# A change to a kernel

A Trainium2 kernel in raw Bass. Each change is traced through the code before it is run; then its result is given, and at the end why.

## The inputs

From the reference program:

~~~python
D_MODEL = 1024
BATCH = 1
SEQ = 1024
DEPTH = 1
RWKV_HEADS = 8
RWKV_HEAD_DIM = 64
RWKV_DIM = RWKV_HEADS * RWKV_HEAD_DIM
DECAY_LORA = 64
ICLR_LORA = 64
GATE_LORA = 128
RWKV_GN_EPS = 64e-5
FOX_HEADS = 8
FOX_HEAD_DIM = 64
FOX_DIM = FOX_HEADS * FOX_HEAD_DIM
Q_BLOCK = 128
SSM_HEADS = 16
SSM_HEAD_DIM = 64
SSM_DIM = SSM_HEADS * SSM_HEAD_DIM
SSM_GROUPS = 2
SSM_STATE = 128
CONV_WIDTH = 4
SSD_CHUNK = 128
SSM_CONV_DIM = SSM_DIM + 2 * SSM_GROUPS * SSM_STATE
NORM_EPS = 1e-5
N_BRANCHES = 3
RWKV_COLS = 3 * RWKV_DIM + DECAY_LORA + ICLR_LORA + GATE_LORA
FOX_COLS = 3 * FOX_DIM + FOX_HEADS
SSM_COLS = SSM_DIM + SSM_CONV_DIM + SSM_HEADS
GATE_COLS = N_BRANCHES * D_MODEL
OFF_FOX = RWKV_COLS
OFF_SSM = OFF_FOX + FOX_COLS
OFF_GATE = OFF_SSM + SSM_COLS
IN_COLS = OFF_GATE + GATE_COLS
N_EXPERTS = 32
N_EXPERT_GROUPS = 4
EXPERTS_PER_GROUP = N_EXPERTS // N_EXPERT_GROUPS
TOP_K = 2
D_EXPERT = 512
DISPATCH_BLOCK = 128
DEEPNORM_ALPHA = (2 * DEPTH) ** 0.25
~~~

The reference program's inputs, by name, type and shape:

~~~text
x: float32 [1, 1024, 1024]
w_in: float32 [1, 1024, 8984]
rwkv_mu: float32 [1, 1792]
rwkv_w0: float32 [1, 512]
rwkv_w_up: float32 [1, 64, 512]
rwkv_a0: float32 [1, 512]
rwkv_a_up: float32 [1, 64, 512]
rwkv_g_up: float32 [1, 128, 512]
rwkv_k_k: float32 [1, 512]
rwkv_k_a: float32 [1, 512]
rwkv_r_k: float32 [1, 512]
rwkv_gn_g: float32 [1, 512]
rwkv_gn_b: float32 [1, 512]
fox_f_bias: float32 [1, 8]
ssm_conv_w: float32 [1, 4, 1536]
ssm_conv_b: float32 [1, 1536]
ssm_dt_bias: float32 [1, 16]
ssm_a_log: float32 [1, 16]
ssm_d: float32 [1, 16]
ssm_norm_g: float32 [1, 1024]
gate_bias: float32 [1, 3, 1024]
w_br_rwkv: float32 [1, 512, 1024]
w_br_fox: float32 [1, 512, 1024]
w_br_ssm: float32 [1, 1024, 1024]
w_out: float32 [1, 1024, 1024]
ln1_g: float32 [1, 1024]
ln1_b: float32 [1, 1024]
router_w: float32 [1024, 32]
router_bias: float32 [32]
exp_w_gate: float32 [1, 32, 1024, 512]
exp_w_up: float32 [1, 32, 1024, 512]
exp_w_down: float32 [1, 32, 512, 1024]
ln2_g: float32 [1, 1024]
ln2_b: float32 [1, 1024]
~~~

## The kernel

This version passes the check below. Parts that the changes do not touch are left out, as marked.

~~~python
from contextlib import ExitStack
import numpy as np
import concourse.bass as bass
from concourse import mybir
F32 = mybir.dt.float32
F32R = mybir.dt.float32r
BF16 = mybir.dt.bfloat16
I32 = mybir.dt.int32
U32 = mybir.dt.uint32
ALU = mybir.AluOpType
ACT = mybir.ActivationFunctionType
AX = mybir.AxisListType
P = 128
D = 1024
T = 1024
KD = D // P
NT = T // P
HALF = 512
RH, HD = 8, 64
RT = RH * HD // P
FH = 8
SH, SG, SN = 16, 2, 128
ST = SH * HD // P
NCONV = 12
TAPS = 4
E, EG, EPG = 32, 4, 8
DE = 512
# ... lines 28 to 40 left out
GATES_IN_SI = [3 * KD - 2, 3 * KD - 1]
GATES_IN_RI, GATES_IN_RC, GATE_IN_FA, GATE_IN_RO = [KD + 5, KD + 6], [KD + 7], KD + 4, KD + 3
# ... lines 43 to 78 left out
    def __init__(self, eng, sem, per_round=0):
        self.eng, self.sem, self.n, self.base, self.per_round = eng, sem, 0, 0, per_round
# ... lines 81 to 89 left out
class Space:
# ... lines 91 to 102 left out
    def sb(self, name, shape, dt=F32):
        return self.ctx.enter_context(self.nc.sbuf_tensor(f"{self.stage}_sb_{name}", shape, dt))
    def ps(self, name, shape, dt=F32):
        return self.ctx.enter_context(self.nc.psum_tensor(f"{self.stage}_ps_{name}", shape, dt))
    def sem(self, name):
        self.sems.append(self.nc.alloc_semaphore(f"{self.stage}_{name}"))
        return self.sems[-1]
# ... lines 110 to 126 left out
def project_parts(nc, out, w, x, halves=(0, 1)):
    for half in halves:
        at = slice(half * HALF, (half + 1) * HALF)
        for k in range(KD):
            last = times(nc, out[:, half, :], (w[0][:, k, :], w[1][:, k, :]), (x[0][:, k, at], x[1][:, k, at]), k == 0,
                         k == KD - 1)
    return last
def split(eng, high, low, full, rounded, count, done, stood):
    eng.sem_inc(stood, 1)
    eng.tensor_copy(high, full).then_inc(rounded, 1)
    wait_apart(eng, rounded, count, stood)
    eng.tensor_tensor(low, full, high, ALU.subtract).then_inc(done, 1)
# ... lines 139 to 141 left out
        self.high, self.low = [k.next_high, s.sb("w_high", [P, KD, P], F32R)], [k.next_low, s.sb("w_low", [P, KD, P], F32R)]
        self.loaded, self.rounded, self.ready, self.stood = (s.sem(n) for n in (
            "w_loaded", "w_rounded", "w_ready", "w_stood"))
# ... lines 145 to 165 left out
        self.high, self.low = [k.next_high, s.sb("w_high", [P, KD, P], F32R)], [k.next_low, s.sb("w_low", [P, KD, P], F32R)]
        self.loaded, self.rounded, self.ready, self.stood = (s.sem(n) for n in (
            "w_loaded", "w_rounded", "w_ready", "w_stood"))
# ... lines 169 to 193 left out
        self.high, self.low = ([t[:, b * self.HK:(b + 1) * self.HK, :] for b in range(2)] for t in (k.next_high, k.next_low))
        self.loaded, self.rounded, self.ready, self.stood = (s.sem(n) for n in (
            "w_loaded", "w_rounded", "w_ready", "w_stood"))
# ... lines 197 to 211 left out
def rwkv_inputs(nc, k):
    with Space(nc, "ri") as s:
# ... lines 214 to 246 left out
        first_rounded, first_ready = s.sem("first_rounded"), s.sem("first_ready")
# ... lines 248 to 726 left out
def rwkv_chunks(nc, k):
    with Space(nc, "rc") as s:
# ... lines 729 to 752 left out
        zeroed, stood, s_summed = [s.sem(f"zeroed{b}") for b in range(2)], s.sem("stood"), s.sem("s_summed")
        def rows(m, at):
            return slice(2 * m * BLK + at * BLK, 2 * m * BLK + at * BLK + BLK)
        def side(n):
# ... lines 757 to 772 left out
        with s.block() as block:
            @block.sync
            def _(sp):
                def step(front, back):
                    if front is None:
                        return
                    c, b, early = front
# ... lines 780 to 805 left out
            def _(pe):
                mm = nc.tensor.matmul
                def fill(c, lo, hi):
                    first = isinstance(c, int) and c == 0
# ... lines 810 to 821 left out
                def products(front, back, n):
                    c, b, early = front
# ... lines 824 to 836 left out
                def level(front, n):
                    c, b, early = front
# ... lines 839 to 871 left out
                def through(back, n):
                    c, b, first = back
# ... lines 874 to 939 left out
            def _(dve):
# ... lines 941 to 946 left out
                def step(front, back):
                    if front is not None:
                        c, b, early = front
# ... lines 950 to 976 left out
            def _(act):
                copy = nc.scalar.copy
# ... lines 979 to 991 left out
                def level(front, n):
                    c, b, early = front
# ... lines 994 to 1008 left out
                def keep_gate(c):
# ... lines 1010 to 1013 left out
                    nc.scalar.activation(gate, ps_g[:, :, :].rearrange("p a b -> p (a b)"), ACT.Sigmoid,
                                         bias=col(k, "gate_bias", g)).then_inc(gate_kept, 1)
# ... lines 1016 to 1035 left out
def rwkv_merge(nc, k):
    with Space(nc, "ro") as s:
# ... lines 1038 to 1041 left out
        high_o, low_o = (s.sb(f"{n}_o", [P, RT, T], F32R) for n in ("high", "low"))
        w_b = s.sb("w_b", [P, RT, P])
        high_b, low_b = ([s.sb(f"{m}_b{b}", [P, RT, P], F32R) for b in range(2)] for m in ("high", "low"))
        gate = [k.room[:, KD + b, :] for b in range(2)]
        w = k.merged[:, KD - 1, :].rearrange("p (a c) -> p a c", a=KD)
        w_in, w_rounded, w_stood, w_ready = (s.sem(n) for n in ("w_in", "w_rounded", "w_stood", "w_ready"))
# ... lines 1048 to 1063 left out
        with s.block() as block:
# ... lines 1065 to 1101 left out
            def _(pool):
                pool.wait_ge(ahead_in, 16)
                split(pool, k.next_high[:, :, :], k.next_low[:, :, :], w[:, :, :], w_rounded, 1, w_ready, w_stood)
                for i in range(KD):
# ... lines 1106 to 1109 left out
                    if i == 2:
                        pool.wait_ge(w_in, 16)
# ... lines 1112 to 1115 left out
            def _(pe):
                def means(i):
                    if i >= 1:
                        pe.wait_ge(centered, i)
                    both(ps_m[0], mat(k, "head_ones"), k.rwkv_oT[:, i, :]).then_inc(summed, 1)
# ... lines 1121 to 1144 left out
                for i in range(KD):
# ... lines 1146 to 1150 left out
                    for half in range(2):
                        q = slice(half * HALF, (half + 1) * HALF)
                        for c in range(RT):
                            if i == 0 and half == 0:
                                pe.wait_ge(o_ready, c + 1)
# ... lines 1156 to 1161 left out
            def _(act):
                act.wait_ge(eps_set, 1)
                def round_o(i):
                    act.wait_ge(gated, i + 1)
                    nc.scalar.copy(high_o[:, i, :], k.rwkv_oT[:, i, :]).then_inc(o_rounded, 1)
# ... lines 1167 to 1190 left out
            def _(dve):
# ... lines 1192 to 1199 left out
                def remain(i):
                    dve.wait_ge(o_rounded, i + 1)
                    nc.vector.tensor_tensor(low_o[:, i, :], k.rwkv_oT[:, i, :], high_o[:, i, :], ALU.subtract).then_inc(o_ready, 1)
                center(0)
                for i in range(RT):
# ... lines 1205 to 1215 left out
                    nc.vector.tensor_tensor(k.rwkv_oT[:, i, :], yn[:, :], flat(ps_g), ALU.mult).then_inc(gated, 1)
# ... lines 1217 to 1226 left out
                for half, ready, done in ((0, (half_done, 1), half_merged), (1, (b_done, KD), merged)):
                    q = slice(half * HALF, (half + 1) * HALF)
                    dve.wait_ge(*ready)
# ... lines 1230 to 1249 stand in the diff
        ps_s = s.ps("s", [P, 2, HALF])
# ... lines 1251 to 1257 stand in the diff
            s.sem(n) for n in ("a_ready", "dt_ready", "cums_ready", "grown", "tok_done", "tok_copied", "row_ready",
                               "end_done", "dec_arg", "dec_ready"))
        x = (k.x_high, k.x_low)
        (v_loaded, small_loaded, cleared, bias_in, projected, small_done, v_done, copied, v_copied, raw_done,
         log_done, last, c_ready, c_stored) = (s.sem(n) for n in (
             "v_loaded", "small_loaded", "cleared", "bias_in", "projected", "small_done", "v_done", "copied", "v_copied",
             "raw_done", "log_done", "last", "c_ready", "c_stored"))
        w = SplitWeights(s, projected, k)
        pairs = FH * HD * 2 // P // 2
        with s.block() as block:
            @block.sync
            def _(sp):
                w.start(sp)
                sp.dma_start(w_small[:, :, :], k.w_small).then_inc(small_loaded, 16)
                sp.wait_ge(cleared, 2)
                sp.dma_start(bias[fs, :], k.f_bias).then_inc(bias_in, 16)
                sp.dma_start(bias[ds, :], k.dt_bias).then_inc(bias_in, 16)
# ... lines 1275 to 1277 left out
                def store(t, b):
                    sp.wait_ge(parted, t + 3)
# ... lines 1280 to 1302 left out
            def _(pe):
                pe.sem_inc(projected, 2)
                for i in range(pairs):
                    for b in range(2):
                        pe.wait_ge(parted, 2 * i + b + 1)
# ... lines 1308 to 1314 stand in the diff
                    for q in range(NT):
# ... lines 1316 to 1332 left out
            def _(act):
# ... lines 1334 to 1342 left out
                nc.scalar.activation(ln[:, :], ln[:, :], ACT.Ln, bias=1.0).then_inc(log_done, 1)
# ... lines 1344 to 1351 left out
                for n in range(NT):
                    act.wait_ge(v_done, n + 1)
                    nc.scalar.copy(k.fox_v[:, n, :], ps_v[n % 2][:, :]).then_inc(v_copied, 1)
# ... lines 1355 to 1357 left out
                act.wait_ge(dec_ready, 2)
# ... lines 1359 to 1365 stand in the diff
                    if t in (4, 6):
                        at = slice((t - 4) // 2 * KD // 2, (t - 2) // 2 * KD // 2)
                        pool.wait_ge(v_loaded, 16)
                        split(pool, high_v[:, at, :], low_v[:, at, :], w_v[:, at, :], rounded, t // 2, v_ready, stood)
# ... lines 1370 to 1372 left out
            def _(dve):
                v = nc.vector
                link = Chain(dve, last)
# ... lines 1376 to 1381 stand in the diff
                    dve.wait_ge(stored[n % 2], 32 * (n // 2) + 32)
                    v.scalar_tensor_tensor(qk_low[n % 2][:, :], ps[n % 2][:, :, :].rearrange("p a b -> p (a b)"),
                                           HD ** -0.5 if n < pairs else 1.0, qk_high[n % 2][:, :], ALU.mult, ALU.subtract
                                           ).then_inc(parted, 1)
                link(v.memset(carry[:, :], 1.0))
                link(v.memset(carry[ds, :].rearrange("p (c t) -> p c t", t=P)[:, :, 0:1], 0.0))
                dve.wait_ge(bias_in, 48)
# ... lines 1389 to 1395 stand in the diff
                v.scalar_tensor_tensor(dt, raw[ds, :], 0.0, ln[ds, :], ALU.max, ALU.add).then_inc(dt_ready, 1)
                dve.wait_ge(dt_ready, 1)
                dve.wait_ge(a_ready, 1)
                link(v.tensor_scalar(raw[ds, :], dt, a_exp[ds, :], -1.0, ALU.mult, ALU.mult))
                v.tensor_tensor_scan(sums[ds, :], carry[ds, :], raw[ds, :], 0.0, ALU.mult, ALU.add).then_inc(cums_ready, 1)
                keep_low(1)
                link(v.tensor_scalar(raw[fs, :], raw[fs, :], 0.0, None, ALU.min))
                link(v.tensor_tensor(raw[fs, :], raw[fs, :], ln[fs, :], ALU.subtract))
                v.tensor_tensor_scan(sums[fs, :], carry[fs, :], raw[fs, :], 0.0, ALU.mult, ALU.add).then_inc(c_ready, 1)
# ... lines 1405 to 1418 left out
def fox_attend(nc, k):
    with Space(nc, "fa") as s:
# ... lines 1421 to 1435 left out
        w_in, w_rounded, w_stood, w_ready = (s.sem(n) for n in ("w_in", "w_rounded", "w_stood", "w_ready"))
        loaded = [s.sem(f"loaded{b}") for b in range(2)]
        (consts, v_kept, short_scored, long_scored, short_max, long_max, short_exp, long_exp, short_turned, long_turned_a,
         long_turned_b, short_copied, long_copied_a, long_copied_b, pv_done, inv_ready, o_ready, o_turned, o_copied) = (
             s.sem(n) for n in (
# ... lines 1441 to 1454 stand in the diff
            return isinstance(h, int) and h == 0 and m == 0
        def last(h, m):
            return isinstance(h, int) and h == FH - 1 and m == PAIRS - 1
        with s.block() as block:
# ... lines 1459 to 1477 left out
            def _(pe):
# ... lines 1479 to 1519 left out
                def times_v(h, b, m):
                    n = PAIRS * h + m
                    pe.wait_ge(o_ready, n + 1)
# ... lines 1523 to 1535 left out
                def head(h, b):
                    for m in range(PAIRS):
                        score_long(h, b, m)
                        if m + 1 < PAIRS:
                            score_short(h, b, m + 1)
                        elif not last(h, m):
                            score_short(h + 1, 1 - b, 0)
                        if not first(h, m):
                            times_v(*before(h, b, m))
                        turn_short(h, b, m)
# ... lines 1546 to 1552 stand in the diff
                        pe.wait_ge(o_ready, PAIRS * FH + 1)
                    if i >= 2:
# ... lines 1555 to 1559 left out
            def _(act):
# ... lines 1561 to 1564 left out
                nc.scalar.activation(gate, ps_t[:, :, :].rearrange("p c t -> p (c t)"), ACT.Sigmoid,
                                     bias=col(k, "gate_bias", GATE_IN_FA)).then_inc(gate_kept, 1)
# ... lines 1567 to 1575 left out
                def exp_long(h, b, m):
# ... lines 1577 to 1580 left out
                    for at in (slice(0, HALF), slice(HALF, end)):
                        nc.scalar.activation(p_long[:, at], ps_long[:, at], ACT.Exp, bias=max_long[:, :]).then_inc(long_exp, 1)
                def copy_short(h, b, m):
                    act.wait_ge(short_turned, PAIRS * h + m + 1)
                    nc.scalar.copy(pt_short[:, 0:m + 1, :], ps_u[:, 0:m + 1, :]).then_inc(short_copied, 1)
                def copy_long_b(h, b, m):
                    act.wait_ge(long_turned_b, PAIRS * h + m + 1)
                    nc.scalar.copy(pt_long[:, LONG:NT - m, :], ps_t[:, LONG:NT - m, :]).then_inc(long_copied_b, 1)
                def head(h, b):
                    for m in range(PAIRS):
                        exp_long(h, b, m)
                        if m + 1 < PAIRS:
                            exp_short(h, b, m + 1)
                        elif not last(h, m):
                            exp_short(h + 1, 1 - b, 0)
# ... lines 1596 to 1602 stand in the diff
                    nc.gpsimd.tensor_copy(v_now[b][:, :, 0:HD], k.fox_v[:, :, bass.ts(h, HD)]).then_inc(v_kept, 1)
                keep_v(0, 0)
# ... lines 1605 to 1607 left out
                pool.dma_start(w[:, :, :], k.w_tiles[T_GATE + KD]).then_inc(w_in, 16)
                pool.wait_ge(w_in, 16)
                split(pool, k.next_high[:, :, :], k.next_low[:, :, :], w[:, :, :], w_rounded, 1, w_ready, w_stood)
# ... lines 1611 to 1616 left out
            def _(dve):
# ... lines 1618 to 1622 left out
                v.tensor_scalar(far[:, :], mat(k, "before"), NEG, None, ALU.mult).then_inc(consts, 1)
# ... lines 1624 to 1626 left out
                dve.sem_inc(o_ready, 1)
# ... lines 1628 to 1638 left out
                def scale_o(h, b, m):
                    n, far_one = PAIRS * h + m, NT - 1 - m
                    dve.wait_ge(pv_done, n + 1)
                    dve.wait_ge(o_ready, n + 1)
                    v.reciprocal(inv[:, :], ps_o[:, :, HD]).then_inc(inv_ready, 1)
                    dve.wait_ge(inv_ready, n + 1)
                    v.tensor_tensor(o[:, m:far_one + 1:far_one - m, bass.ts(h, HD)], ps_o[:, :, 0:HD],
                                    inv[:, :].unsqueeze(2).to_broadcast([P, 2, HD]), ALU.mult).then_inc(o_ready, 1)
                def head(h, b):
                    for m in range(PAIRS):
                        reduce_long(h, b, m)
                        if m + 1 < PAIRS:
                            reduce_short(h, b, m + 1)
                        elif not last(h, m):
                            reduce_short(h + 1, 1 - b, 0)
                        if not first(h, m):
# ... lines 1655 to 1661 stand in the diff
                    v.tensor_copy(k.fox_oT[:, :, i * P:(i + 1) * P], ps_t[:, (i % 2) * 4:(i % 2) * 4 + 4, :]
                                  ).then_inc(o_copied, 1)
                dve.wait_ge(o_copied, NT)
def ssm_inputs(nc, k):
    with Space(nc, "si") as s:
        spare = k.mixer_oT.rearrange("p a t -> p (a t)")
        raw = spare[:, 2 * T:3 * T + 8]
# ... lines 1669 to 1685 left out
        with s.block() as block:
# ... lines 1687 to 1723 left out
            def _(act):
# ... lines 1725 to 1728 left out
                def copy_in(t, b):
                    act.wait_ge(projected, t + 3)
                    act.wait_ge(convolved, t + 2)
                    nc.scalar.copy(raw[:, 8:8 + T], ps[b][:, :, :].rearrange("p a b -> p (a b)")).then_inc(copied, 1)
                def body(t, b, turn):
# ... lines 1734 to 1739 left out
                    if turn and isinstance(t, int):
                        act.wait_ge(turned, t + 3)
                        nc.scalar.copy(k.ssm_tok[:, :, bass.ts(t, P)], ps_t[:, :, :]).then_inc(turn_copied, 1)
# ... lines 1743 to 1747 left out
                nc.scalar.activation(out[0][:, :], ps[0][:, :, :].rearrange("p a b -> p (a b)"), ACT.Sigmoid,
                                     bias=col(k, "gate_bias", GATES_IN_SI[0])).then_inc(gate_kept, 1)
# ... lines 1750 to 1772 left out
            def _(dve):
                dve.sem_inc(convolved, 2)
                nc.vector.memset(raw[:, 0:8], 0.0).then_inc(pads, 1)
# ... lines 1776 to 2107 left out
def merge_branch(nc, k, n, made):
    n_c, at, o = RT, n * RT, k.mixer_oT
    with Space(nc, f"mg{n}") as s:
        w_b = s.sb("w_b", [P, RT, P])
        high_b, low_b = ([s.sb(f"{m}_b{b}", [P, RT, P], F32R) for b in range(2)] for m in ("high", "low"))
# ... lines 2113 to 2117 left out
        b_in, b_rounded, b_ready, b_stood, o_rounded, o_ready = (s.sem(m) for m in (
            "b_in", "b_rounded", "b_ready", "b_stood", "o_rounded", "o_ready"))
        g_done, b_done, g_ready, merged, termed, summing, before_in, stored = (s.sem(m) for m in (
# ... lines 2121 to 2134 left out
        with s.block() as block:
# ... lines 2136 to 2166 left out
            def _(pe):
                pe.sem_inc(g_done, 2)
                pe.sem_inc(b_done, 2)
                for r in range(KD // 2):
                    for b in range(2):
# ... lines 2172 to 2175 left out
                        pe.wait_ge(o_ready, n_c)
                        pe.wait_ge(termed, i + 1)
# ... lines 2178 to 2185 left out
            def _(act):
                act.sem_inc(g_ready, 2)
                def sigmoid(i, b):
# ... lines 2189 to 2191 left out
                    act.wait_ge(termed, i + 2)
                    nc.scalar.activation(gate, flat(ps_g[b]), ACT.Sigmoid, bias=col(k, "gate_bias", i + n * KD)
                                         ).then_inc(g_ready, 1)
                for c in range(n_c):
                    nc.scalar.copy(high_o[c], o[:, c, :]).then_inc(o_rounded, 1)
                act.wait_ge(b_in, 16)
                for sem, at in ((before_in, slice(0, 2)), (rest_in, slice(2, KD))):
# ... lines 2199 to 2204 left out
                act.wait_ge(termed, n_own + 2)
# ... lines 2206 to 2208 left out
            def _(dve):
                dve.sem_inc(termed, 2)
                dve.sem_inc(merged, 2)
                for c in range(n_c):
                    dve.wait_ge(o_rounded, c + 1)
                    nc.vector.tensor_tensor(low_o[c], o[:, c, :], high_o[c], ALU.subtract).then_inc(o_ready, 1)
                dve.wait_ge(before_in, 16)
                def term(i, b):
# ... lines 2217 to 2229 left out
                    dve.sem_inc(termed, 1)
# ... lines 2231 to 2235 left out
def merge_ssm(nc, k):
    gates = [k.mixer_oT[:, c, :] for c in range(RT)] + [k.ssm[:, ST + c, :] for c in range(NCONV - ST)]
    with Space(nc, "mg2") as s:
# ... lines 2239 to 2241 left out
        (used, gate_kept, o_rounded, o_ready, termed, summed, before_in) = (s.sem(m) for m in (
            "used", "gate_kept", "o_rounded", "o_ready", "termed", "summed", "before_in"))
        y_gated, y_squared, squares_summed, root_done, inv_done, normed, eps_set = (s.sem(m) for m in (
            "y_gated", "y_squared", "squares_summed", "root_done", "inv_done", "normed", "eps_set"))
        PER = ST // SG
        last, eps = k.ssm[:, ST - 1, :], s.sb("eps", [P, 1])
        made_in, n_own = s.sem("made_in"), KD - len(GATES_IN_SI)
# ... lines 2249 to 2256 stand in the diff
            return p[:, :, :].rearrange("p a b -> p (a b)")
        with s.block() as block:
            @block.sync
            def _(sp):
                w.start(sp)
                for i in range(1, n_own):
                    w.load(sp, k, i, T_GATE + 2 * KD + i)
                for i in range(KD):
# ... lines 2265 to 2275 stand in the diff
            def _(pool):
                for t in range(1, n_own + KD):
# ... lines 2278 to 2280 left out
                nc.gpsimd.tensor_copy(k.first_high, k.merged[:, :, 0:P]).then_inc(first_rounded, 1)
            @block.tensor
            def _(pe):
# ... lines 2284 to 2305 left out
                for i in range(KD):
# ... lines 2307 to 2309 left out
                    else:
                        pe.wait_ge(termed, i - 3)
                    pe.wait_ge(w.ready, t + 2)
                    for half in range(2):
                        q = slice(half * HALF, (half + 1) * HALF)
                        for c in range(ST):
                            if i == 0:
                                pe.wait_ge(o_ready, half * ST + c + 1)
# ... lines 2318 to 2323 left out
            def _(act):
# ... lines 2325 to 2336 left out
                for i in range(n_own):
# ... lines 2338 to 2340 left out
                    if i == n_own - 2:
                        act.wait_ge(half_left, 1)
                        act.wait_ge(normed, PER)
                        for half in range(2):
                            if half == 1:
                                act.wait_ge(used, n_own + 2)
                            for c in range(ST):
                                nc.scalar.copy(k.x_high[:, c, tokens[half]], k.ssm[:, c, tokens[half]]).then_inc(o_rounded, 1)
# ... lines 2349 to 2354 stand in the diff
                nc.vector.scalar_tensor_tensor(last, last, col(k, "ssm_d", ST - 1), flat(k.last_y), ALU.mult, ALU.add).then_inc(taken, 1)
# ... lines 2356 to 2362 left out
                for t in range(PER, ST):
# ... lines 2364 to 2366 left out
                for half in range(2):
                    for c in range(ST):
                        dve.wait_ge(o_rounded, half * ST + c + 1)
                        nc.vector.tensor_tensor(k.x_low[:, c, tokens[half]], k.ssm[:, c, tokens[half]],
                                                k.x_high[:, c, tokens[half]], ALU.subtract).then_inc(o_ready, 1)
                dve.wait_ge(before_in, 16)
                for i in range(KD - 1):
# ... lines 2374 to 2381 left out
                    nc.vector.tensor_tensor(term[b][:, :], gates[i], flat(ps[(n_own + i) % 4]), ALU.mult).then_inc(termed, 1)
                    dve.wait_ge(termed, i + 1)
                    nc.vector.tensor_tensor(k.merged[:, i, :], k.merged[:, i, :], term[b][:, :], ALU.add).then_inc(summed, 1)
                    if i == 2:
                        dve.wait_ge(first_w_rounded, 1)
                        nc.vector.tensor_tensor(k.first_w_low, k.w_out_raw[0], k.first_w_high, ALU.subtract).then_inc(first_w_ready, 1)
# ... lines 2388 to 2390 left out
                for half, ready in ((0, (half_done, 1)), (1, (used, n_own + KD + 2))):
# ... lines 2392 to 2397 left out
                    if half == 0:
                        dve.wait_ge(summed, KD - 1)
                        dve.wait_ge(last_summed, 1)
                        dve.wait_ge(first_rounded, 1)
                        nc.vector.tensor_tensor(k.first_low, k.merged[:, :, 0:P], k.first_high, ALU.subtract).then_inc(first_ready, 1)
                dve.wait_ge(last_summed, 2)
                dve.wait_ge(first_ready, 1)
def layer_norm(nc, dve, link, r, out, ln, mv, stats, sd, halves, stood, aggregated, wait_root):
    v = nc.vector
    link(v.bn_stats(stats[:, 0, :], r[:, 0:HALF]))
    v.bn_stats(stats[:, 1, :], r[:, HALF:D]).then_inc(halves, 1)
    wait_apart(dve, halves, aggregated[2], stood)
# ... lines 2410 to 2415 left out
def choose_experts(nc, k, link, bias, grids, rows, lo, hi):
# ... lines 2417 to 2419 left out
    best, first, second, g_one, g_best = (t[:, 0:n_t * EG] for t in rows)
# ... lines 2421 to 2431 left out
    link(tt(sel, k.aff[:, lo:hi, :], bias[:, :].unsqueeze(1).to_broadcast([P, n_t, E]), ALU.add))
# ... lines 2433 to 2438 left out
    link(tt(by_group(oh1), by_group(oh1), of_group, ALU.mult))
# ... lines 2440 to 2450 stand in the diff
        ln = s.sb("ln", [P, 2, D])
# ... lines 2452 to 2456 left out
        rows = [s.sb(n, [P, NT * EG]) for n in ("best", "first", "second", "g_one", "g_best")]
        picks, IDLE_PRODUCTS = s.sem("picks"), 18
        ps = [s.ps(f"t{b}", [P, 2, HALF]) for b in range(2)]
        ps_t = s.ps("turn", [P, KD, P])
# ... lines 2461 to 2467 stand in the diff
             "ln_in", "router_in", "projected", "mixed", "aggregated", "root_done", "x1_ready", "turned",
             "turn_copied", "logits_done", "logits_copied", "aff_ready", "eps_set", "last",
             "halves", "stood"))
        x_rows = k.x.rearrange("a (n p) d -> (a n) p d", p=P)
        x1_rows = k.x1_d.rearrange("(n p) d -> n p d", p=P)
        def tiles(eng, body):
            with eng.Fori(0, NT // 2) as i:
                for b in range(2):
                    body(2 * i + b, b)
        with s.block() as block:
            @block.sync
# ... lines 2479 to 2485 stand in the diff
                sp.dma_start(b_r[:, :], k.router_b.partition_broadcast(P)).then_inc(router_in, 16)
# ... lines 2487 to 2493 left out
                with sp.Fori(0, NT // 2 - 1) as i:
# ... lines 2495 to 2502 left out
            def _(pool):
                def round_off(t, b):
                    pool.wait_ge(projected, t + 1)
                    nc.gpsimd.tensor_copy(high[b][:, :, :], k.merged[:, :, bass.ts(t, P)]).then_inc(high_ready, 1)
# ... lines 2507 to 2512 left out
            def _(pe):
# ... lines 2514 to 2566 left out
                for n in range(IDLE_PRODUCTS):
                    mm(ps[0][:, n % 2, :], high[1][:, n % KD, :], w_high[n % 4][:, 0, 0:HALF], start=True, stop=True)
# ... lines 2569 to 2571 left out
            def _(act):
                act.sem_inc(turn_copied, 2)
# ... lines 2574 to 2580 stand in the diff
                    act.wait_ge(aggregated, t + 1)
                    nc.scalar.activation(sd[:, :], mv[:, 1:2], ACT.Sqrt, bias=eps[:, :]).then_inc(root_done, 1)
                def out_of_psum(t, b):
                    act.wait_ge(turned, t + 3)
                    act.wait_ge(logits_done, t + 1)
                    nc.scalar.copy(xt[b][:, :, :], ps_t[:, :, :]).then_inc(turn_copied, 1)
                def keep_logits(t, b):
                    act.wait_ge(logits_done, t + 3)
                    nc.scalar.copy(k.aff[:, bass.ds(t, 1), :].rearrange("p a e -> p (a e)"), ps_l[b][:, 0:E]
# ... lines 2590 to 2619 left out
            def _(dve):
# ... lines 2621 to 2625 left out
                def rest(t, b):
                    dve.wait_ge(high_ready, t + 1)
                    dve.wait_ge(projected, t + 1)
                    v.tensor_tensor(low[b][:, :, :], k.merged[:, :, bass.ts(t, P)], high[b][:, :, :], ALU.subtract
                                    ).then_inc(low_ready, 1)
                dve.sem_inc(low_ready, 1)
# ... lines 2632 to 2638 stand in the diff
                    link = Chain(dve, last)
                    link.base = t * 3
# ... lines 2641 to 2671 left out
        both, upto, before, again = (s.sb(n, [P, E * NT]) for n in ("both", "upto", "before", "again"))
# ... lines 2673 to 2742 left out
                mm(ps_rank[:, :, :], mat(k, "before"), by_tile[0], start=True, stop=False)
# ... lines 2744 to 2781 left out
def load_expert(eng, k, e, part, h, to=None):
    to = part if to is None else to
# ... lines 2784 to 2786 left out
def experts(nc, k):
    with Space(nc, "ex") as s:
        high, low = k.high, [s.sb(f"low{n}", [P, KD * DE], F32R) for n in range(3)]
# ... lines 2790 to 2810 left out
        def pairs(eng, body, lo=0, hi=E // 2, first=0):
# ... lines 2812 to 3152 left out
def combine(nc, k):
    with Space(nc, "cb") as s:
# ... lines 3155 to 3168 left out
        with s.block() as block:
# ... lines 3170 to 3219 left out
            def _(dve):
                v = nc.vector
                v.memset(eps[:, :], LN_EPS).then_inc(eps_set, 1)
                def join(t):
# ... lines 3224 to 3231 left out
                    v.tensor_scalar(less[b][:, :], total[b][:, :], -1.0 / D, None, ALU.mult).then_inc(mean_ready, 1)
# ... lines 3233 to 3255 left out
        self.w_fox_v, self.w_small, self.rwkv_w_up, self.rwkv_a_up, self.rwkv_g_up = (
            a["w_fox_v"], a["w_small"], a["rwkv_w_up"], a["rwkv_a_up"], a["rwkv_g_up"])
        self.f_bias, self.dt_bias, self.a_log, self.w_br, self.w_out = (
            a["f_bias"], a["dt_bias"], a["a_log"], a["w_br"], a["w_out"])
# ... lines 3260 to 3263 left out
def trunk(nc, aps, stages=None):
    k = Trunk(aps)
    Space.held = []
    with ExitStack() as ctx:
        def sb(name, shape, dt=F32):
            return ctx.enter_context(nc.sbuf_tensor(name, shape, dt))
# ... lines 3270 to 3277 left out
        early = ctx.enter_context(ExitStack())
        room = early.enter_context(nc.sbuf_tensor("room", [P, NCONV - SG, T], F32))
# ... lines 3280 to 3289 left out
        k.x1_d = scratch("x1_d", (T, D))
        k.y_rows = scratch("y_rows", (2 * T, D))
        def run(*every):
            for stage in every:
                if stages is None or stage.__name__ in stages:
                    stage(nc, k)
# ... lines 3296 to 3302 stand in the diff
            k.next_high, k.next_low = (mixer_sb(n, [P, KD, P], F32R) for n in ("next_high", "next_low"))
            with ExitStack() as rwkv:
                k.gate_out = rwkv.enter_context(nc.semaphore("gate_out"))
                k.slab, k.rwkv_mats, k.decays = (rwkv.enter_context(nc.sbuf_tensor(n, shape, F32)) for n, shape in (
                    ("slab", [P, KD, T]), ("rwkv_mats", [P, N_MATS - RWKV_MATS]),
                    ("decays", [P, RT, NT])))
# ... lines 3309 to 3315 stand in the diff
            run(fox_project, fox_attend, merge_fox)
            ssm_life = ExitStack()
            k.ssm = ssm_life.enter_context(nc.sbuf_tensor("ssm", [P, NCONV, T], F32, side="right"))
            k.ssm_tok = room[:, :, :].rearrange("p a t -> p (a t)").rearrange("p (c d) -> p c d", c=NT)
            with ExitStack() as gating:
                k.ps_z = gating.enter_context(nc.psum_tensor("sm_ps_z", [P, 2, HALF], F32))
                run(ssm_inputs)
                k.ssm_zs, k.ssm_acc = (mixer_sb(n, [P, T]) for n in ("ssm_zs", "ssm_acc"))
                run(ssm_mix)
            ssm_life.close()
            def over_ssm(name, shape, dt=F32):
# ... lines 3327 to 3335 stand in the diff
        with ExitStack() as landing:
            k.xb = [landing.enter_context(nc.sbuf_tensor(f"xb{n}", [P, D], F32)) for n in range(2)]
            k.landed = [landing.enter_context(nc.sbuf_tensor(f"landed{n}", [P, KD * DE], F32)) for n in range(3)]
            k.high = [landing.enter_context(nc.sbuf_tensor(f"high{n}", [P, KD * DE], F32R)) for n in range(3)]
            k.landing = [[landing.enter_context(nc.semaphore(f"landing{n}{h}")) for h in range(2)] for n in range(3)]
            k.x_in = [landing.enter_context(nc.semaphore(f"x_in{b}")) for b in range(2)]
            k.over_end = landing.enter_context(nc.sbuf_tensor("over_end", [P, E], F32))
            k.x1_in = [landing.enter_context(nc.semaphore(f"x1_in{n}")) for n in range(3)]
            run(route, experts, overflow_experts, combine)
def lay_out(inputs):
    a = {n: np.asarray(v) for n, v in inputs.items()}
    w_in = a["w_in"][0]
# ... lines 3348 to 3393 left out
~~~

## The check

Each version is built for the chip and then run in the instruction-level simulator with its race detector on. The run must end, and the outputs must be finite and agree with the reference within bounds. A version can fail by a data race, a semaphore race, a deadlock, NaN or inf, wrong values, a read of memory that it has not written, or a refusal by the build. The simulator fills memory that was never written with NaN and refuses most reads of bytes that still belong to an earlier tile. The race detector takes semaphore waits and drains, with what follows from them, as order. Queue order serves between TensorE's matmuls and transposes, except in the row-tile case below; on another engine it does not order a compute instruction's write after an earlier compute instruction's read, whatever the distance. It also counts as data races, when nothing orders them, two engines on one PSUM bank and 32-partition quadrant, reads included; two matmuls from different row tiles of one tiling mode into one bank and quadrant; and two Pool instructions in which different Q7 cores both read or both write the same 16 partitions, the cores being counted from each operand's start partition. A wait on an engine's compute instruction covers its earlier compute instructions. Most reads of SBUF or PSUM bytes last written under another tensor's name are refused, padding included.

## Change 1, to the kernel above

~~~diff
--- before.py
+++ after.py
@@ -1230,20 +1230,21 @@
                     nc.vector.tensor_tensor(k.merged[:, i, q], gate[i % 2][:, q], ps_m[i % 2][:, half, :], ALU.mult).then_inc(done, 1)
                 dve.wait_ge(half_merged, 1)
                 dve.wait_ge(merged, KD)
-DT_AT, SMALL = 32, 48
+DT_AT, SMALL, LOW_AT = 32, 48, 64
 def fox_project(nc, k):
     with Space(nc, "fp") as s:
         w_v = k.mixer_oT.rearrange("p a (b c) -> p (a b) c", c=HALF)
         high_v, low_v = s.sb("high_v", [P, KD, HALF], F32R), s.sb("low_v", [P, KD, HALF], F32R)
         w_small = k.room[:, 5, 0:KD * SMALL].rearrange("p (a b) -> p a b", a=KD)
-        high_small, low_small = (s.sb(f"{n}_small", [P, KD, SMALL], F32R) for n in ("high", "low"))
+        both_small = s.sb("both_small", [P, KD, LOW_AT + SMALL], F32R)
+        high_small, low_small = both_small[:, :, 0:SMALL], both_small[:, :, LOW_AT:]
         qk_high, qk_low = ([s.sb(f"qk_{n}{b}", [P, T], F32R) for b in range(2)] for n in ("high", "low"))
         c_high, c_low = (s.sb(f"c_{n}", [FH, T], F32R) for n in ("high", "low"))
         raw, ab, ln, sums = (k.room[0:SMALL, 6 + n, :] for n in range(4))
         fs, ds = slice(0, FH), slice(DT_AT, SMALL)
         carry, dt = k.room[0:SMALL, 4, :], ab[ds, :]
         bias, a_exp = s.sb("bias", [SMALL, 1]), s.sb("a_exp", [SMALL, 1])
-        last_row = s.sb("last_row", [P, P])
+        last_row = k.room[:, 5, KD * SMALL:KD * SMALL + P]
         qk_d = k.fox_qk.rearrange("n (t two) d s -> n t (two d) s", two=2)
         ps = [s.ps(f"t{b}", [P, 2, HALF]) for b in range(2)]
         ps_v = [s.ps(f"v{b}", [P, HALF]) for b in range(2)]
@@ -1251,7 +1252,7 @@
         ps_tok = ps_s[:, 0, 0:2 * NT * SH].rearrange("p (c h) -> p c h", c=NT)
         ps_end = ps_s[:, 1, 0:NT * SH].rearrange("p (c h) -> p c h", c=NT)
         stored = [s.sem(f"stored{b}") for b in range(2)]
-        parted = s.sem("parted")
+        parted, gap_cleared = s.sem("parted"), s.sem("gap_cleared")
         rounded, v_ready, small_ready, cums_stored, stood = (s.sem(n) for n in (
             "rounded", "v_ready", "small_ready", "cums_stored", "stood"))
         (a_ready, dt_ready, cums_ready, grown, tok_done, tok_copied, row_ready, end_done, dec_arg, dec_ready) = (
@@ -1308,7 +1309,18 @@
                         w.project(nc, k, ps[b], 2 * i + b, b).then_inc(projected, 1)
                         if 2 * i + b == 0:
                             pe.wait_ge(small_ready, 1)
-                            project_parts(nc, ps_s[0:SMALL, :, :], (high_small, low_small), x).then_inc(small_done, 1)
+                            pe.wait_ge(gap_cleared, 1)
+                            for half in range(2):
+                                q = slice(half * HALF, (half + 1) * HALF)
+                                nc.tensor.matmul(ps_s[0:LOW_AT + SMALL, half, :], both_small[:, 0, :], x[0][:, 0, q],
+                                                 start=True, stop=False)
+                                for d in range(KD):
+                                    nc.tensor.matmul(ps_s[0:SMALL, half, :], high_small[:, d, :], x[1][:, d, q],
+                                                     start=False, stop=False)
+                                    if d >= 1:
+                                        m = nc.tensor.matmul(ps_s[0:LOW_AT + SMALL, half, :], both_small[:, d, :], x[0][:, d, q],
+                                                             start=False, stop=d == KD - 1)
+                            m.then_inc(small_done, 1)
                 pe.wait_ge(cums_ready, 1)
                 pe.wait_ge(raw_done, 2)
                 for n, t in ((0, dt), (1, sums[ds, :])):
@@ -1359,7 +1371,7 @@
             @block.gpsimd
             def _(pool):
                 pool.wait_ge(small_loaded, 16)
-                split(pool, high_small[:, :, :], low_small[:, :, :], w_small[:, :, :], rounded, 1, small_ready, stood)
+                split(pool, high_small, low_small, w_small[:, :, :], rounded, 1, small_ready, stood)
                 w.cut(pool, 1, 1)
                 for t in range(2, 2 * pairs):
                     w.cut(pool, t, t % 2)
@@ -1376,6 +1388,7 @@
                 dve.sem_inc(parted, 2)
                 v.memset(bias[:, :], 0.0).then_inc(cleared, 1)
                 v.memset(a_exp[:, :], 0.0).then_inc(cleared, 1)
+                v.memset(both_small[:, :, SMALL:LOW_AT].bitcast(F32), 0.0).then_inc(gap_cleared, 1)
                 v.tensor_copy(last_row[:, :], mat(k, "ident")[:, P - 1:P].to_broadcast([P, P])).then_inc(row_ready, 1)
                 def keep_low(n):
                     dve.wait_ge(copied, n + 1)
@@ -1389,7 +1402,9 @@
                 keep_low(0)
                 dve.wait_ge(small_done, 1)
                 dve.wait_ge(k.merged_out, 16)
-                link(v.tensor_scalar(raw[:, :], ps_s[0:SMALL, :, :].rearrange("p a b -> p (a b)"), bias[:, :], None, ALU.add))
+                link(v.tensor_copy(raw[:, :], ps_s[LOW_AT:LOW_AT + SMALL, :, :].rearrange("p a b -> p (a b)")))
+                link(v.scalar_tensor_tensor(raw[:, :], ps_s[0:SMALL, :, :].rearrange("p a b -> p (a b)"), bias[:, :], raw[:, :],
+                                            ALU.add, ALU.add))
                 link(v.tensor_scalar(ab[:, :], raw[:, :], -1.0, None, ALU.mult))
                 v.tensor_tensor(ab[:, :], ab[:, :], raw[:, :], ALU.min).then_inc(raw_done, 1)
                 dve.wait_ge(log_done, 2)
@@ -1441,14 +1456,9 @@
                  "consts", "v_kept", "short_scored", "long_scored", "short_max", "long_max", "short_exp", "long_exp",
                  "short_turned", "long_turned_a", "long_turned_b", "short_copied", "long_copied_a", "long_copied_b",
                  "pv_done", "inv_ready", "o_ready", "o_turned", "o_copied"))
-        def units(eng, head):
-            head(0, 0)
-            head(1, 1)
-            with eng.Fori(1, FH // 2 - 1) as r:
-                for b in range(2):
-                    head(2 * r + b, b)
-            head(FH - 2, 0)
-            head(FH - 1, 1)
+        def units(head):
+            for h in range(FH):
+                head(h, h % 2)
         def before(h, b, m):
             return (h, b, m - 1) if m >= 1 else (h - 1, 1 - b, PAIRS - 1)
         def first(h, m):
@@ -1546,7 +1556,7 @@
                         turn_long(h, b, m)
                 score_short(0, 0, 0)
                 pe.wait_ge(gate_kept, 1)
-                units(pe, head)
+                units(head)
                 times_v(FH - 1, 1, PAIRS - 1)
                 for i in range(NT):
                     if i == 0:
@@ -1596,7 +1606,7 @@
                         copy_short(h, b, m)
                         copy_long_b(h, b, m)
                 exp_short(0, 0, 0)
-                units(act, head)
+                units(head)
             @block.gpsimd
             def _(pool):
                 def keep_v(h, b):
@@ -1655,7 +1665,7 @@
                             scale_o(*before(h, b, m))
                         copy_long_a(h, b, m)
                 reduce_short(0, 0, 0)
-                units(dve, head)
+                units(head)
                 scale_o(FH - 1, 1, PAIRS - 1)
                 for i in range(NT):
                     dve.wait_ge(o_turned, i + 1)
@@ -2249,8 +2259,8 @@
         half_left = s.sem("half_left")
         silu_done, taken, grow_added = s.sem("silu_done"), s.sem("taken"), s.sem("grow_added")
         half_done, last_termed, last_summed = s.sem("half_done"), s.sem("last_termed"), s.sem("last_summed")
-        first_w_rounded, first_w_ready, first_rounded, first_ready = (s.sem(n) for n in (
-            "first_w_rounded", "first_w_ready", "first_rounded", "first_ready"))
+        first_w_rounded, second_w_rounded, first_w_ready, first_rounded, first_ready = (s.sem(n) for n in (
+            "first_w_rounded", "second_w_rounded", "first_w_ready", "first_rounded", "first_ready"))
         w = SplitWeights(s, used, k)
         tokens = [slice(half * HALF, (half + 1) * HALF) for half in range(2)]
         def flat(p):
@@ -2265,11 +2275,13 @@
                     if i == 0:
                         sp.dma_start(k.w_out_raw[0], k.w_out[:, 0:2, :]).then_inc(k.w_out_in[0], 16)
                     if i == 3:
-                        sp.wait_ge(o_ready, 2 * ST)
+                        sp.wait_ge(termed, 2)
                         sp.dma_start(k.w_out_raw[1], k.w_out[:, 2:4, :]).then_inc(k.w_out_in[1], 16)
                     if i == 5:
                         sp.wait_ge(first_w_ready, 1)
                         sp.dma_start(k.w_out_raw[2], k.w_out[:, 4:6, :]).then_inc(k.w_out_in[2], 16)
+                        sp.wait_ge(termed, 4)
+                        sp.dma_start(k.w_out_raw[3], k.w_out[:, 6:8, :]).then_inc(k.w_out_in[3], 16)
                     sp.wait_ge(w.ready, n_own + i + 1)
                     sp.dma_start(w.full[:, :, :], k.w_br[i, :, 2 * RT:2 * RT + ST, :]).then_inc(w.loaded, 16)
             @block.gpsimd
@@ -2349,6 +2361,9 @@
                 act.wait_ge(k.w_out_in[0], 16)
                 act.wait_ge(o_ready, 2 * ST)
                 nc.scalar.copy(k.first_w_high, k.w_out_raw[0]).then_inc(first_w_rounded, 1)
+                act.wait_ge(k.w_out_in[1], 16)
+                nc.scalar.copy(k.second_w_high, k.w_out_raw[1]).then_inc(second_w_rounded, 1)
+                act.wait_ge(second_w_rounded, 1)
             @block.vector
             def _(dve):
                 nc.vector.memset(eps[:, :], NORM_EPS).then_inc(eps_set, 1)
@@ -2440,11 +2455,9 @@
     link(tt(by_group(oh2), by_group(oh2), of_group, ALU.mult))
 def out_project(nc, k):
     with Space(nc, "op") as s:
-        last_raw = s.sb("w", [P, 2, D])
-        w_raw = [*k.w_out_raw, last_raw[:, :, :]]
-        rest_high, rest_low = (s.sb(n, [P, KD - 2, D], F32R) for n in ("w_high", "w_low"))
-        w_high, w_low = ([first] + [rest[:, 2 * n:2 * n + 2, :] for n in range(KD // 2 - 1)] for first, rest in (
-            (k.first_w_high, rest_high), (k.first_w_low, rest_low)))
+        w_raw = k.w_out_raw
+        w_high = [k.first_w_high, k.second_w_high] + [s.sb(f"w_high{n}", [P, 2, D], F32R)[:, :, :] for n in (2, 3)]
+        w_low = [k.first_w_low] + [s.sb(f"w_low{n}", [P, 2, D], F32R)[:, :, :] for n in (1, 2, 3)]
         high, low = ([first, s.sb(f"{n}1", [P, KD, P], F32R)] for n, first in (("high", k.first_high), ("low", k.first_low)))
         r = [s.sb(f"r{b}", [P, D]) for b in range(2)]
         x1 = [s.sb(f"x1{b}", [P, D]) for b in range(2)]
@@ -2461,7 +2474,7 @@
         ps_l = [s.ps(f"l{b}", [P, HALF]) for b in range(2)]
         x_in = [s.sem(f"x_in{b}") for b in range(2)]
         stored = [s.sem(f"stored{b}") for b in range(2)]
-        w_in = [*k.w_out_in, s.sem("w_in3")]
+        w_in = k.w_out_in
         w_rounded, w_ready, high_ready, low_ready = (s.sem(n) for n in ("w_rounded", "w_ready", "high_ready", "low_ready"))
         (ln_in, router_in, projected, mixed, aggregated, root_done, x1_ready, turned, turn_copied,
          logits_done, logits_copied, aff_ready, eps_set, last, halves, stood) = (s.sem(n) for n in (
@@ -2479,7 +2492,6 @@
             def _(sp):
                 for b in range(2):
                     sp.sem_inc(stored[b], 16)
-                sp.dma_start(w_raw[3], k.w_out[:, KD - 2:KD, :]).then_inc(w_in[3], 16)
                 for n in range(2):
                     sp.dma_start(ln[:, n, :], k.ln1[n:n + 1, :].partition_broadcast(P)).then_inc(ln_in, 16)
                 sp.dma_start(w_r[:, :, :], k.router_w).then_inc(router_in, 16)
@@ -2574,7 +2586,7 @@
                 act.sem_inc(logits_copied, 2)
                 act.sem_inc(logits_done, 2)
                 act.wait_ge(eps_set, 1)
-                for n in range(1, KD // 2):
+                for n in range(2, KD // 2):
                     act.wait_ge(w_in[n], 16)
                     nc.scalar.copy(w_high[n], w_raw[n]).then_inc(w_rounded, 1)
                 def root(t):
@@ -2632,7 +2644,8 @@
                 for n in range(1, KD // 2):
                     if n == KD // 2 - 1:
                         rest(1, 1)
-                    dve.wait_ge(w_rounded, n)
+                    if n >= 2:
+                        dve.wait_ge(w_rounded, n - 1)
                     v.tensor_tensor(w_low[n], w_raw[n], w_high[n], ALU.subtract).then_inc(w_ready, 1)
                 dve.wait_ge(ln_in, 32)
                 def norm(t, b):
@@ -3296,7 +3309,8 @@
         with ExitStack() as mixers:
             def mixer_sb(name, shape, dt=F32):
                 return mixers.enter_context(nc.sbuf_tensor(name, shape, dt))
-            k.mixer_oT = k.rwkv_oT = k.fox_oT = mixer_sb("mixer_oT", [P, RT, T])[:, :, :]
+            k.mixer_oT = k.rwkv_oT = k.fox_oT = early.enter_context(
+                nc.sbuf_tensor("mixer_oT", [P, RT, T], F32, side="right"))[:, :, :]
             k.room = room
             k.bonus, k.gate_in = room[:, 0:RT, :], room[:, RT, :]
             k.x_high, k.x_low = mixer_sb("x_high", [P, KD, T], F32R), mixer_sb("x_low", [P, KD, T], F32R)
@@ -3309,7 +3323,7 @@
                 run(rwkv_inputs, rwkv_chunks)
             k.merged_out = early.enter_context(nc.semaphore("merged_out"))
             k.merged = room[:, 0:KD, :]
-            k.w_out_in = [early.enter_context(nc.semaphore(f"w_out_in{n}")) for n in range(KD // 2 - 1)]
+            k.w_out_in = [early.enter_context(nc.semaphore(f"w_out_in{n}")) for n in range(KD // 2)]
             run(rwkv_merge)
             k.dt_tok, k.cums_tok, k.dec, k.end = (mixer_sb(n, [P, NT, SH]) for n in ("dt_tok", "cums_tok", "dec", "end"))
             k.fox_v = room[:, 0:4, :].rearrange("p a (b c) -> p (a b) c", c=FH * HD)
@@ -3327,9 +3341,9 @@
                 return early.enter_context(nc.sbuf_tensor(name, shape, dt, side="right"))[:, :, :]
             over_ssm("ssm_gates", [P, NCONV - ST, T])
             k.first_low, k.first_high = (over_ssm(n, [P, KD, P], F32R) for n in ("first_low", "first_high"))
-            w_out_second = over_ssm("w_out_second", [P, 2, T])
-            k.first_w_low, k.first_w_high = (over_ssm(n, [P, 2, T], F32R) for n in ("first_w_low", "first_w_high"))
-            k.w_out_raw = [room[:, KD:KD + 2, :], w_out_second, room[:, KD:KD + 2, :]]
+            k.second_w_high, k.first_w_low, k.first_w_high = (over_ssm(n, [P, 2, T], F32R) for n in (
+                "second_w_high", "first_w_low", "first_w_high"))
+            k.w_out_raw = [room[:, KD:KD + 2, :], k.mixer_oT[:, 0:2, :], room[:, KD:KD + 2, :], k.mixer_oT[:, 2:4, :]]
             run(merge_ssm)
         run(out_project)
         early.close()
~~~

### Trace

1. The hunks, in order.
- `LOW_AT = 64`; `both_small` [128, 8, 112] F32R replaces `high_small` and `low_small`, now views at columns 0:48 and 64:112. `last_row` moves to `room[:, 5, 384:512]`.
- New semaphore `gap_cleared`.
- PE: the small projection becomes explicit matmuls into `ps_s[0:112]` and `ps_s[0:48]`.
- Pool: `split` takes the views.
- DVE: memset of the gap, columns 48:64, through `.bitcast(F32)`.
- DVE: `raw` is built from two PSUM reads.
- `units` is unrolled in Python, with three call sites changed (PE, ACT, DVE).
- `merge_ssm`: new semaphore `second_w_rounded`; SP waits `termed` 2 and 4 and loads `w_out_raw[1]` and `[3]`; ACT copies into `second_w_high`.
- `out_project`: `w_raw`, `w_high`, `w_low`, `w_in` rebuilt; one DMA removed; the ACT loop starts at 2; the DVE waits shift.
- `trunk`: `mixer_oT` moves to `early`, right side; four `w_out_in`; the `over_ssm` list changes; `w_out_raw[1]` and `[3]` are `mixer_oT[:, 0:2]` and `[:, 2:4]`.

2. Who writes `both_small` before PE reads it? Pool's `split` writes 0:48 and 64:112 and raises `small_ready` on the subtract, after waiting on `rounded`. DVE writes 48:64 and raises `gap_cleared`. PE waits `small_ready` 1 and `gap_cleared` 1. All 112 columns are covered, and the two writers touch disjoint bytes. Whether the builder accepts an F32-viewed write into a float32r operand, the Trainium skill does not say; 0.0 has the same bits in both.

3. Does the accumulation give the sum? Each half of `ps_s` is 512 fp32, one bank. Half 0: `start=True` on partitions 0:112 touches ⌈112/32⌉ = 4 quadrants. The Trainium skill, page "PSUM — Partial Sum Buffer", states that such a matmul clears the bits of the bank on the quadrants written and then sets them for its columns. At d=0, `high_small·x_low` adds on 0:48. At d=1 to 7, that product adds on 0:48 and `both_small·x_high` adds on 0:112. Rows 0:48 end as high·x_high + high·x_low, rows 48:64 as zero, rows 64:112 as low·x_high. Half 1 starts in another bank and leaves half 0 alone. All matmuls contract over 128 partitions from partition 0, so no second row tile appears. `m` is the d=7, half 1 matmul, and matmuls complete in order, so `small_done` covers all of them.

4. Are the DVE reads legal and ordered? `dve.wait_ge(small_done, 1)` stands before them. The copy reads PSUM partitions 64:112 and writes `raw` on 0:48: 48 partitions starting at a quadrant boundary. Whether the builder allows this shift for 48 partitions, the Trainium skill does not say. The `scalar_tensor_tensor` has one PSUM tensor input, and its SBUF inputs `bias` and `raw` both start at partition 0. `link` chains the copy to it. The result is (high terms + bias) + low term. PE's later writes to `ps_tok` and `ps_end` stand behind `pe.wait_ge(raw_done, 2)`, and `raw_done` is raised by a DVE instruction after both reads.

5. Is the write to `last_row` ordered? It now lands in `room[:, 5, 384:512]`. `w_small` occupies columns 0:384 of that row (8 × 48), so the two are disjoint. `raw`, `ab`, `ln`, `sums` are rows 6 to 9, `carry` row 4, `fox_v` rows 0 to 3. But `k.merged = room[:, 0:KD, :]` includes row 5, and a semaphore `k.merged_out` lives across stages: `dve.wait_ge(k.merged_out, 16)` is a DMA-sized count, placed after `keep_low(0)` and directly before the first write to `raw` (row 6). The copy `v.tensor_copy(last_row[:, :], ...)` is issued at the top of the DVE stream, ahead of that wait.

6. What does that DMA read? The line that raises `merged_out` is left out. The printed lines bound it. SP issues `sp.dma_start(w_small[:, :, :], k.w_small)` into row 5 directly after `w.start(sp)` with no printed wait on `merged_out`, and `link(v.memset(carry[:, :], 1.0))` writes all 1024 columns of row 4 before `dve.wait_ge(k.merged_out, 16)`. Both are unchanged lines. They suggest that rows 4 and 5 are free at stage entry, all columns at least for row 4, while the wait stands ahead of the writes to row 6 onward. A store that left columns 0:384 of row 5 free but still read 384:512 would need a split of the row at column 384, not at HALF (512). The suspicion is weakened, not fully closed.

7. `units`: the old order was heads 0, 1, then r = 1, 2 giving 2 to 5, then 6, 7, with b = h % 2. The new loop gives the same pairs. `first` and `last` test `isinstance(h, int)` and stay true only for (0, 0) and (7, PAIRS − 1). Counts such as `PAIRS * h + m + 1` are now constants of equal value.

8. Loads into `mixer_oT` in `merge_ssm`. `gates[0..3]` are `mixer_oT[:, c, :]`. DVE trip i reads `gates[i]` in the multiply that raises `termed` to i + 1. `termed` ≥ 2 means gates 0 and 1 are read, and the i == 3 DMA overwrites rows 0:2. `termed` ≥ 4 means gates 2 and 3 are read, and the i == 5 DMA overwrites rows 2:4. Only DVE raises `termed` in the printed lines. Any other reader of these rows in lines 2284 to 2348 is left out.

9. Can SP's new waits deadlock? n_own = 8 − 2 = 6. `termed` 2 needs branch tiles 0 and 1, whose weights SP loads at i = 0 and 1. SP reaches i = 3 after issuing loads 0, 1, 2. `termed` 4 needs tile 3, loaded at the end of i = 3, before i = 5. DVE at i == 2 waits `first_w_rounded`, which ACT raises after `w_out_in[0]` and `o_ready` 16, neither behind the new waits. ACT's new tail waits `w_out_in[1]`, which follows `termed` 2, and no DVE line waits on it. No cycle forms.

10. `second_w_high` is the first written use of those bytes under its name, over the closed `ssm`. It takes the place and size (2 × 1024 × 4 = 8 KiB) of `w_out_second`, so the offsets relative to `ssm` are unchanged; `mixer_oT` shifts `ssm` and the overlays equally by 16 KiB. The old DMA waited `o_ready` 16. The new writer follows `act.wait_ge(o_ready, 2 * ST)` on ACT, the same guard. `act.wait_ge(second_w_rounded, 1)` ends the write inside the stage.

11. `out_project`. ACT n = 2 waits `w_in[2]`, n = 3 waits `w_in[3]`, and `w_rounded` goes 1, 2. DVE n = 1 has no wait: it reads `w_raw[1]` and `second_w_high`, both complete before ACT's last wait in the earlier stage; the stage barrier is in `Space`, left out. DVE n = 2 waits 1, n = 3 waits 2, matching. `w_ready` still counts 3. PE's waits in lines 2514 to 2566 are left out; any wait on `w_rounded` 3 there would never be met, and no printed line has one. The removed DMA takes `w_in3` and `last_raw` with it.

12. Space. `fox_project`: `both_small` is 8 × 112 × 4 = 3584 B against 3072 B, and `last_row` frees 512 B: net zero. `out_project`: before 8 + 24 + 24 = 56 KiB, now 16 + 24 = 40 KiB, with `mixer_oT` adding 16 KiB: net zero. `mixer_oT` enters `early` while `mixers` is open, on the right side, where later right tensors stack after it.

13. Weighing. No printed line gives a certain fault. The riskiest accesses are the early write of `last_row` in row 5, supported by the unchanged unguarded writes to rows 4 and 5, and the DMAs into `mixer_oT`, closed by `sp.wait_ge(termed, 2)` and `sp.wait_ge(termed, 4)`. Residual risks are a build refusal of the partition-shifted copy or the bitcast memset, then a race on row 5. The version is expected to pass.

Verdict before the run: it passes the check (chance of passing: 66 in 100).

### Result

The version passed the check. It also gave the right result on a Trainium2 chip.

## Why change 1 passed

A near version read memory that it had not written, or went out of bounds:

~~~text
RuntimeError: Attempt to read data for sbuf tensor w_out_second (id: 137) accessed memory that's potentially conflicting with
  - mixer_oT (line 3311, 
~~~

From that version to this one (the hunks that bear on the fault; 5 others are left out):

~~~diff
--- before.py
+++ after.py
@@ -3310,5 +3310,6 @@
             def mixer_sb(name, shape, dt=F32):
                 return mixers.enter_context(nc.sbuf_tensor(name, shape, dt))
-            k.mixer_oT = k.rwkv_oT = k.fox_oT = mixer_sb("mixer_oT", [P, RT, T])[:, :, :]
+            k.mixer_oT = k.rwkv_oT = k.fox_oT = early.enter_context(
+                nc.sbuf_tensor("mixer_oT", [P, RT, T], F32, side="right"))[:, :, :]
             k.room = room
             k.bonus, k.gate_in = room[:, 0:RT, :], room[:, RT, :]
@@ -3343,7 +3344,6 @@
             k.second_w_high, k.first_w_low, k.first_w_high = (over_ssm(n, [P, 2, T], F32R) for n in (
                 "second_w_high", "first_w_low", "first_w_high"))
-            k.w_out_raw = [room[:, KD:KD + 2, :], k.mixer_oT[:, 0:2, :], room[:, KD:KD + 2, :]]
+            k.w_out_raw = [room[:, KD:KD + 2, :], k.mixer_oT[:, 0:2, :], room[:, KD:KD + 2, :], k.mixer_oT[:, 2:4, :]]
             run(merge_ssm)
-        k.w_out_raw[1] = early.enter_context(nc.sbuf_tensor("w_out_second", [P, 2, T], F32))[:, :, :]
         run(out_project)
         early.close()
~~~

The easiest place to break was the raw slice `w_out_raw[1]`, which crosses a stage boundary. `merge_ssm` loads it by DMA into `k.mixer_oT[:, 0:2, :]` after `sp.wait_ge(termed, 2)`. `out_project` reads it at n = 1 of `v.tensor_tensor(w_low[n], w_raw[n], w_high[n], ALU.subtract)`, after `mixers` has closed.

The deciding rule is the check's, and the message shows it: most reads of SBUF or PSUM bytes last written under another tensor's name are refused. The line that keeps this version right is `early.enter_context(nc.sbuf_tensor("mixer_oT", [P, RT, T], F32, side="right"))`. `early.close()` follows `run(out_project)`, so the writer and the reader use one live tensor under one name.

The near version left `mixer_oT` in `mixers`. After `run(merge_ssm)` it rebound `k.w_out_raw[1]` to a fresh tensor, `w_out_second`. The DMA had already gone into `mixer_oT`, and no printed line writes `w_out_second`. The message names that pair of tensors but not the instruction, which is likely the subtract at n = 1, since ScalarE's loop in this version runs over `range(2, KD // 2)`; that loop is not printed for the near version. Whether the near version's bytes would have lined up on a chip: not run.

In the kernel before the change, `w_out_second` came from `over_ssm`, lived in `early`, and was loaded under its own name.

The trace in hindsight. Steps 3, 8, 9 and 11 carried the forecast, and their counts recompute.

The trace missed the risk that the near version shows. Step 12 treated the move of `mixer_oT` as space and stacking, and step 11 checked order without asking whether the tensor outlives `mixers`.

Left-out lines stood under step 4 (one increment of `raw_done` is printed, PE waits for 2), step 6 (the `merged_out` DMA, inferred), step 8 (other readers) and step 11 (stage barrier, PE waits).

The result settles that the build accepts the bitcast memset and the copy from partitions 64:112 to 0:48, and that the detector reports no race on `last_row`. The chip run gave the right result.

To carry over. When a change parks data in an existing SBUF tensor for a later stage, check that the tensor's context stays open past the last read, or that nothing is written over those bytes under another name before it, and that the reader uses the name under which the bytes were written, not a new tensor placed over them.
